# A change to a kernel

A Trainium2 kernel in raw Bass. Each change is traced through the code before it is run; then its result is given, and at the end why.

## The inputs

From the reference program:

~~~python
D_MODEL = 1024
BATCH = 1
SEQ = 128
DEPTH = 2
DEC_BATCH = 1
DEC_SEQ = 1024
PAST_LEN = 128
GRID_W = 64
N_RET_LAYERS = (DEPTH + 1) // 2
N_ATT_LAYERS = DEPTH // 2
HY_W = D_MODEL // 2
HY_EMB = 33
HY_BANDS = (HY_EMB - 1) // 2
HY_FF = 64
HY_TARGET = 1e-2
HY_FAST = 0.3
HY_SLOW = 1.5
RET_W = D_MODEL // 2
RET_HEADS = 4
RET_HEAD_DIM = RET_W // RET_HEADS
RET_CHUNK = 128
DIFF_HEADS = 8
DIFF_HEAD_DIM = D_MODEL // (2 * DIFF_HEADS)
Q_BLOCK = 128
ROPE_BASE = 10000.0
N_EXPERTS = 16
EC_FACTOR = 2
EXPERT_FF = 1024
EVEN_IN = 3 * HY_W + 4 * RET_W
EPS = 1e-6
kernel_name = "hyena_retnet_diffattn_ec_diffusion_step"
~~~

The reference program's inputs, by name, type and shape:

~~~text
x_prompt: float32 [1, 128, 1024]
x_sample: float32 [1, 1024, 1024]
state_ret: float32 [1, 1, 2, 4, 128, 128]
cache_k: float32 [1, 1, 128, 8, 128]
cache_v: float32 [1, 1, 128, 8, 128]
c: float32 [1, 1024]
c_ctx: float32 [1024]
w_mod: float32 [2, 1024, 6144]
b_mod: float32 [2, 6144]
norm1_g: float32 [2, 1024]
norm2_g: float32 [2, 1024]
w_in_even: float32 [1, 1024, 3584]
hy_short_w: float32 [1, 3, 1536]
hy_short_b: float32 [1, 1536]
hy_f1_w: float32 [1, 33, 64]
hy_f1_b: float32 [1, 64]
hy_freq1: float32 [1, 64]
hy_f2_w: float32 [1, 64, 64]
hy_f2_b: float32 [1, 64]
hy_freq2: float32 [1, 64]
hy_f3_w: float32 [1, 64, 2048]
hy_bias: float32 [1, 2, 512]
ret_decay: float32 [1, 2, 4]
w_out_even: float32 [1, 1024, 1024]
w_in_odd: float32 [1, 1024, 3072]
lam_q1: float32 [1, 64]
lam_k1: float32 [1, 64]
lam_q2: float32 [1, 64]
lam_k2: float32 [1, 64]
subln_g: float32 [1, 128]
w_out_odd: float32 [1, 1024, 1024]
moe_router: float32 [2, 1024, 16]
moe_wg: float32 [2, 16, 1024, 1024]
moe_wu: float32 [2, 16, 1024, 1024]
moe_wd: float32 [2, 16, 1024, 1024]
final_g: float32 [1024]
~~~

## The kernel

This version passes the check below. Parts that the changes do not touch are left out, as marked.

~~~python
from contextlib import ExitStack
import itertools
import math
import numpy as np
import concourse.bass as bass
from concourse import mybir
ALU = mybir.AluOpType
ACT = mybir.ActivationFunctionType
AX = mybir.AxisListType
F32 = mybir.dt.float32
I32 = mybir.dt.int32
U32 = mybir.dt.uint32
P = 128
# ... lines 14 to 20 left out
AH = 8
NE = 16
CAPL, CAPC = 2 * LAT // NE, 2 * CTX // NE
# ... lines 24 to 30 left out
def tables():
# ... lines 32 to 38 left out
    for name, f, sg in (("cos", np.cos, np.ones(512)), ("sin", np.sin, side)):
# ... lines 40 to 89 left out
def build(nc, a, out, tab):
    with ExitStack() as ctx:
        def sb(name, shape, dt=F32):
            return ctx.enter_context(nc.sbuf_tensor(name, shape, dt))
        made = {}
        shared = {"n10.": ("n.", 0), "n20.": ("n.", 1), "n11.": ("n.", 2), "n21.": ("n.", 3), "z.": ("n.", 4),
                  "o0.": ("o.", 0), "o1.": ("o.", 1), "e0.": ("e.", 0), "e1.": ("e.", 1),
                  "m0.": ("m.", 0), "m1.": ("m.", 1)}
        adds = {"n.ssq": T, "n.var": 3, "n.std": 3, "n.xn": T, "n.tA": T, "n.tD": T, "n.evA": T, "n.evD": T,
                "n.y": 0, "n.g": 0,
                "o.g": 4, "o.gev": 4, "o.mm": 2 * T, "o.x": 2 * T, "o.x_out": 16 * 8, "o.xn_out": 16 * 8,
                "m.big_free": 1,
                "e.tab": 64, "e.lg": 4, "e.lpart": 3, "e.sub": 1, "e.exp": 1, "e.aff": 1, "e.at": 3, "e.affT": 3,
                "e.aft_out": 16, "e.bc0": 7 * 16, "e.bc1": 8 * 16, "e.oh": NE, "e.ranked": NE, "e.ix": NE,
                "e.pe_ctx": 15, "e.act_ctx": 14, "e.dve_ctx": 4,
                "e.fr": NE, "e.frev": NE, "e.idx": NE, "e.xs0": 8 * 16, "e.xs1": 8 * 16, "e.ti": 2 * NE, "e.te": 2 * NE,
                "e.gu": 8 * NE, "e.sg": 8 * NE, "e.hid": 8 * NE, "e.d": 8 * NE, "e.dn": 8 * NE,
                "e.to": NE, "e.rows": NE, "e.added": 16 * NE, "e.scattered": NE}
        N_SPLIT = 6
        carried = {"e.cast": ("e.pe_ctx", 0), "e.cb": ("e.pe_ctx", 1), "e.cx": ("e.pe_ctx", 5), "e.c0": ("e.pe_ctx", 10),
                   "e.c1": ("e.pe_ctx", 11), "e.cm": ("e.pe_ctx", 13),
                   "e.cbev": ("e.act_ctx", 0), "e.cxev": ("e.act_ctx", 4), "e.c0ev": ("e.act_ctx", 9),
                   "e.c1ev": ("e.act_ctx", 12), "e.coh": ("e.dve_ctx", 0), "e.xctx": ("e.dve_ctx", 2),
                   "a.kt": ("r.kt", T), "a.s": ("r.stmm", 16), "a.t": ("r.sc", T), "a.pv": ("h.x", 8),
# ... lines 114 to 120 stand in the diff
        def common(name):
            head, _, tail = name.partition(".")
            pre, k = shared.get(head + ".", (head + ".", 0))
            name = pre + tail if _ else name
            base, off = carried.get(name, (name, 0))
            return base, off + (k * adds[base] if k else 0), name
        def s(name):
            name = common(name)[0]
            if name not in made:
                made[name] = ctx.enter_context(nc.semaphore(name))
            return made[name]
        ahead = {"e.dn": 1, "e.to": 1, "e.rows": 1, "e.hid": 1, "e.scattered": 1}
        def at(name, value):
            base, off, name = common(name)
            return s(base), value + off + ahead.get(name, 0)
        ring = sb("ring", [P, NS, U])
        hT = sb("hT", [P, DK * NT])
        yT = sb("yT", [P, DK * NT])
        big = sb("big", [P, 2 * T * D])
        misc = sb("misc", [P, 2048])
        ident = sb("ident_sb", [P, P])
        colA = sb("colA", [P, P])
        colB = sb("colB", [P, 80])
        modc = sb("modc", [P, 2, 48, 2])
        amul = sb("amul", [P, 2, 2, 8, 2])
        scond = sb("scond", [P, 8, 2])
# ... lines 147 to 157 left out
        ones = gstf[:, 0:P]
        gmv = gstf[:, 0:72].rearrange("p (j c) -> p j c", c=2)
        ps = ctx.enter_context(nc.psum_tensor("ps", [P, 8, 512], F32))
        def bank(b, n=1):
# ... lines 162 to 173 left out
        def w_units(w, cols):
            return [unit(w[:, c:c + 512].rearrange("(k p) n -> p k n", p=P)) for c in cols]
# ... lines 176 to 201 left out
        swap_unit = unit(None)
        ctx_unit = unit(None)
# ... lines 204 to 206 left out
        def slot(n):
            return ring[:, n % NS, :]
        def landed(eng, n, more=0):
            eng.wait_ge(*at(f"slot{n % NS}_landed", 16 * (n // NS + 1) + more))
        def free(ins, n):
            ins.then_inc(s(f"slot{n % NS}_free"), 1)
# ... lines 213 to 249 left out
        qfb = [yT[:, i:i + 1024].rearrange("p (d n) -> p d n", d=2) for i in (1024, 3072)]
        vdec = yT[:, 2048:3072].rearrange("p (d n) -> p d n", d=2)
        sctx = yT[:, 3072:4096].rearrange("p (d n) -> p d n", d=2)
        bnb = yT[:, 4096:4312].rearrange("p (j c) -> p j c", c=6)
        zT = [big[:, i * 4608:(i + 1) * 4608].rearrange("p (c t) -> p c t", c=4) for i in range(2)]
        vt = [hT[:, 4096:5248], hT[:, 2048:3200]] + [big[:, 13824 + 1152 * (i % 4):14976 + 1152 * (i % 4)] for i in range(2, 8)]
        yb = [big[:, 9216 + 2048 * i:11264 + 2048 * i] for i in range(2)]
        xe = yT[:, 2304:4352].rearrange("p (e f c) -> p e f c", e=4, f=2)
        spec = [hT[:, 2048 * i:2048 * i + 2048].rearrange("p (r f c) -> p r f c", r=4, f=2) for i in range(3)]
        wb = hT[:, 6144:8192].rearrange("p (e f c) -> p e f c", e=4, f=2)
        specc = hT[:, 8192:8704].rearrange("p (b f c) -> p b f c", b=2, f=2)
        xcev = hT[:, 8704:9216].rearrange("p (b f c) -> p b f c", b=2, f=2)
        hbrow = yT[:, 5760:6784].rearrange("p (l n) -> p l n", l=1)
        kctx = misc[:, :].rearrange("p (o f c) -> p o f c", o=2, f=2)
        grow = misc[:, :].rearrange("p (g d) -> p g d", g=2)
        kTa = big[:, 0:9216].rearrange("p (h t) -> p h t", h=AH)
        va = big[:, 9216:18432].rearrange("p (t d) -> p t d", t=T)
        qTa = yTv
        cosT = misc[:, 0:1024]
        sinT = misc[:, 1024:2048]
        eb = hT[:, 0:4608].rearrange("p (b m k) -> p b m k", b=2, m=2)
        aT = hT[:, 4608:5760]
        oh = hT[:, 5760:6784].rearrange("p (t d) -> p t d", t=8)
        cv = hT[:, 6912:7936]
        ohs = [misc[:, 0:1024].rearrange("p (t d) -> p t d", t=8), oh]
# ... lines 275 to 281 stand in the diff
        cxaT = slot(ctx_unit)[:, 2048:3072].rearrange("p (h q) -> p h q", h=AH)
        cxo = slot(ctx_unit)[:, 3072:4096].rearrange("p (h d) -> p h d", h=AH)
        cxnm = gstf[:, 96:112].rearrange("p (m h) -> p m h", m=2)
        cxsum = gstf[:, 112:128].rearrange("p (m h) -> p m h", m=2)
        cxinv = gstf[:, 128:144].rearrange("p (m h) -> p m h", m=2)
        cxssq, cxvar, cxstd, cxr = (gstf[:, 144 + 8 * i:152 + 8 * i] for i in range(4))
        ckrow = misc[:, 0:1024]
        xs = [big[:, i * D:(i + 1) * D] for i in range(2)]
        xsT = [big[:, 4096 + i * 1152:4096 + (i + 1) * 1152].rearrange("p (k c) -> p k c", k=8) for i in range(2)]
        hid = big[:, 6400:7552].rearrange("p (k c) -> p k c", k=8)
        sg = [big[:, 7552 + i * CAP:7552 + (i + 1) * CAP] for i in range(2)]
        orow = [big[:, 9216 + i * D:9216 + (i + 1) * D] for i in range(2)]
        bc = [big[:, 13312 + i * LAT:13312 + (i + 1) * LAT] for i in range(2)]
        xc = hT[:, 0:2048].rearrange("p (e k c) -> p e k c", e=NE, k=DK)
        oc = hT[:, 2048:4096].rearrange("p (d n) -> p d n", d=DK)
        octr = hT[:, 4096:6144].rearrange("p (g d) -> p g d", g=2)
        gc = hT[:, 6144:6400]
        gcT = hT[:, 6400:6656].rearrange("p (g n) -> p g n", g=2)
        ohc = hT[:, 6656:6912]
        cmp_ = hT[:, 6912:8448]
        cntc = hT[:, 8448:8480].rearrange("p (a e) -> p a e", a=2)
        rankc = hT[:, 8480:8496]
        aff = yT[:, 0:144].rearrange("p (t e) -> p t e", t=T)
        affm = yT[:, 144:288].rearrange("p (t e) -> p t e", t=T)
        affT = yT[0:NE, 512:512 + NT]
# ... lines 307 to 328 left out
        for i in range(2):
            start_plan += [("sine", i, 0), ("mod", next(mods), 0)]
        for o in range(2):
            for j in range(2 * T):
                start_plan.append(("tap", o, j))
                if j % 6 in (1, 5):
                    start_plan.append(("mod", next(mods), 0))
            start_plan.append(("sum", o, 0))
            for j in range(9):
                start_plan.append(("dft", o, j))
                if j % 4 < (3, 2)[o] and j < 8:
                    start_plan.append(("mod", next(mods), 0))
# ... lines 341 to 353 left out
        for p, sp_ in split.items():
            sp_["sums"] = [slot(n)[:, 2048 * i:2048 * i + 2048].rearrange("p (k t) -> p k t", k=4)
                           for n in held[p][:2] for i in range(2)]
        split["p."]["last_sum"] = [v.rearrange("p (k t) -> p k t", k=2) for v in split["p."]["last_sum"]]
        def quadrant(n, o, d):
            return slot(n).rearrange("p (k n) -> p k n", k=DK)[:, 4 * d:4 * d + 4, 256 * o:256 * o + 256]
# ... lines 360 to 369 left out
        steps = [(h, q) for h in range(AH) for q in range(8)]
# ... lines 371 to 393 left out
        def _(sp):
            def first(dst, src, name):
                sp.dma_start(dst, src).then_inc(s(name), 16)
            def load(n):
                src, ready = units[n]
                if n in held["p."][2:] + held["q."][2:]:
                    sp.sem_inc(s(f"slot{n % NS}_landed"), 16)
# ... lines 401 to 403 left out
                if n >= NS:
                    sp.wait_ge(*at(f"slot{n % NS}_free", n // NS))
                if src is None:
                    sp.sem_inc(s(f"slot{n % NS}_landed"), 16)
                    return
                dst = slot(n) if len(src.shape) == 2 else slot(n).rearrange("p (k n) -> p k n", k=src.shape[1])
                sp.dma_start(dst, src).then_inc(s(f"slot{n % NS}_landed"), 16)
            def experts(l):
                base = exp_units[l]
                def pair(i, last):
                    for ee in range(2):
                        for j in range(6):
                            n = base + 6 * ee + j
                            sp.wait_ge(*at(f"slot{n % NS}_free", n // NS + 3 * i))
                            sp.dma_start(slot(n).rearrange("p (k n) -> p k n", k=DK),
                                         expert_src(l, 2 * i + ee, j).rearrange("(k p) n -> p k n", p=P)
                                         ).then_inc(s(f"slot{n % NS}_landed"), 16)
# ... lines 421 to 450 left out
        def _(pool):
            def ld(dst, src, name):
                pool.dma_start(dst, src).then_inc(s(name), 16)
            pool.sem_inc(s("e.scattered"), ahead["e.scattered"])
            both = a["hy_f3_w"][0].rearrange("p (o d c) -> p o d c", o=2, d=2)
            for to in (slice(0, 64), slice(64, P)):
                ld(f3w[to], both[:, :, 0, :], "c.small")
                ld(f3b[to], both[:, :, 1, :], "c.small")
            ld(f1w[:, 64:P], a["hy_f1_w"][0], "c.small")
            ld(f2w[:, 64:P], a["hy_f2_w"][0], "c.small")
            for i, name in enumerate(("hy_f1_b", "hy_freq1", "hy_f2_b", "hy_freq2")):
                ld(fcol[64:P, i:i + 1], a[name][0].rearrange("(p o) -> p o", o=1), "c.small")
            ld(small[:, :], tab["small"], "c.small")
            ld(cdft[:, :, :], tab["ctx_dft"], "c.small")
            pool.wait_ge(*at("c.rows", 16 * 9))
            pool.wait_ge(*at("f.in", 16 * 7))
            ld(fwd_c, tab["fwd_cos"], "f.dft")
            ld(fwd_s, tab["fwd_sin"], "f.dft")
            pool.wait_ge(*at("f.sin", 2))
            ld(hbrow, a["hy_bias"].rearrange("l o c -> l (o c)").partition_broadcast(P), "f.hb")
            def load_x(src_l, src_c, tiles=range(T)):
                for t in tiles:
                    src = src_l[t * P:(t + 1) * P, :] if t < 8 else src_c
                    ld(X[:, t, :], src, f"x{t}.landed")
            for o in range(2):
                if o == 1:
                    load_x(a["x_sample"][0], a["x_prompt"][0], (8, 7, 6, 5))
                for u in range(4):
                    kt, f = u // 2, u % 2
                    pool.wait_ge(*at("f.spec", 9 * o + 2 * u + 2))
# ... lines 481 to 485 left out
                pool.wait_ge(*at("f.spec", 9 * (o + 1)))
# ... lines 487 to 491 left out
            ld(rtab, tab["decay"], "r.tab")
            ld(dk[:, 0:1, :], a["ret_decay"].rearrange("o d h -> o (d h)").partition_broadcast(P), "r.tab")
            for i, name in enumerate(("lam_q1", "lam_k1", "lam_q2", "lam_k2")):
                ld(lamv[:, i:i + 1, :], a[name].partition_broadcast(P), "r.tab")
# ... lines 496 to 502 left out
            for d, dst in ((0, sfwd), (1, sbwd[:, 7, :])):
                ld(dst.rearrange("p (h n) -> p h n", h=RH),
# ... lines 505 to 510 left out
            ld(zT[0][:, 0, :], ud[0], "h.u0")
            ld(zT[0][:, 1:4, :], ud[1:4].rearrange("c p t -> p c t"), "h.u0b")
            ld(zT[1], ud[4:8].rearrange("c p t -> p c t"), "h.u1")
            ld(kctx, kcd, "h.kctx")
            def hyena():
                ch = Chain(pool, "pool.chain")
                tt = nc.gpsimd.tensor_tensor
                def context(i):
# ... lines 519 to 533 left out
                    tt(gs_, gs_, t1, ALU.add).then_inc(s("h.cs"), 1)
                    pool.wait_ge(*at("h.cs", i + 1))
                context(0)
                for i in range(8):
                    if i < 7:
                        context(i + 1)
                    if 2 <= i < 6:
# ... lines 541 to 543 left out
                        ld(zT[1][:, i - 2, :], ud[8 + i - 2], "h.u2")
            hyena()
            def after_mixer(l):
# ... lines 547 to 549 left out
                for tiles in by_three:
# ... lines 551 to 555 left out
                    if tiles[0] == 6:
                        pool.wait_ge(*at(f"o{l}.mm", 18))
                        m = f"e{l}."
                        ld(rw.rearrange("p (k e) -> p k e", k=DK),
                           a["moe_router"][l].rearrange("(k p) e -> p k e", p=P), m + "tab")
                        ld(pick, tab["pick"], m + "tab")
                        ld(lower, tab["lower"], m + "tab")
                        ld(iota, tab["iota"], m + "tab")
# ... lines 564 to 595 left out
                    pool.indirect_dma_start(
                        out=xd, out_offset=bass.IndirectOffsetOnAxis(ap=idx[:, e % 2, 0:1], axis=0), in_=orow[e % 2],
                        in_offset=None, compute_op=ALU.add).then_inc(s(m + "added"), 16)
                    pool.wait_ge(*at(m + "added", 16 * e + 16))
                    pool.sem_inc(s(m + "scattered"), 1)
            after_mixer(0)
            experts(0)
            load_x(xd, None, range(8))
            pool.wait_ge(*at("e0.xctx", 2))
            pool.dma_start(xcd, X[:, 8, :]).then_inc(s("x8.stored"), 16)
            ld(misc[:, 0:2048].rearrange("p (a n) -> p a n", a=2), tab["rope"], "a.rope")
            def swap_halves(h):
                b = h % 2
                if h >= 2:
                    pool.wait_ge(*at("a.s", 2 * 8 * (h - 1)))
                for lo in (0, 64):
                    to, of = slice(lo, lo + 64), slice(64 - lo, 128 - lo)
                    ld(qTs[b][to, :], qTa[of, h, 0:LAT], f"a.sw{b}")
                    ld(kTs[b][to, :], kTa[of, h, 512:LAT], f"a.sw{b}")
            pool.wait_ge(*at("q.rope", 16))
            landed(pool, swap_unit)
            swap_halves(0)
            ld(ckrow, a["cache_k"][0, 0].rearrange("t h d -> t (h d)"), "a.ck")
            swap_halves(1)
            pool.wait_ge(*at("a.kctx", 2))
# ... lines 621 to 626 stand in the diff
            pool.wait_ge(*at("q.mm", mm_of("q.", len(odd_jobs) - 1)))
            ld(cv, a["cache_v"][0, 0].rearrange("t h d -> t (h d)"), "a.cv")
            def norm_head(ch, h):
                pool.wait_ge(*at("a.var", h + 1))
                x, y, w = gstf[:, 48:56], gstf[:, 60:68], gstf[:, 72:80]
                tt = nc.gpsimd.tensor_tensor
                ch(nc.gpsimd.tensor_scalar(y.bitcast(I32), y.bitcast(I32), -1.0, float(0x5f3759df), ALU.mult, ALU.add))
                for _ in range(4):
                    ch(tt(w, y, y, ALU.mult))
                    ch(tt(w, w, x, ALU.mult))
                    ch(nc.gpsimd.tensor_scalar(w, w, -0.5, 1.5, ALU.mult, ALU.add))
                    ch(tt(y, w, y, ALU.mult))
                r = y.rearrange("p (t o) -> p t o", o=1).to_broadcast([P, 8, P])
                tt(ohs[h % 2], ohs[h % 2], r, ALU.mult).then_inc(s("a.on"), 1)
                pool.wait_ge(*at("a.on", h + 1))
            roots = Chain(pool, "pool.roots")
            for h in range(2, AH):
                swap_halves(h)
                norm_head(roots, h - 2)
            norm_head(roots, AH - 2)
            pool.wait_ge(*at("m1.big_free", 1))
            pool.wait_ge(*at("x8.stored", 16))
            load_x(xd, xcd)
            norm_head(roots, AH - 1)
            after_mixer(1)
            experts(1)
            ld(misc[:, 0:1024].rearrange("p (o d) -> p o d", o=1),
# ... lines 654 to 662 left out
        def _(pe):
# ... lines 664 to 668 left out
            tr(ps[:, 0, 0:P], big[:, 0:P], ident[:, :]).then_inc(s("c.colT"), 1)
            tr(ps[:, 1, 0:73], big[0:73, P:2 * P], ident[0:73, 0:73]).then_inc(s("c.colT"), 1)
            pe.wait_ge(*at("c.cols", 2))
# ... lines 672 to 680 left out
            pe.wait_ge(*at("c.scond", 1))
            pe.wait_ge(*at("mod.zero", 1))
            sel = small[:, 12:14].rearrange("p (o c) -> p o c", o=1).to_broadcast([P, 48, 2])
            def mod_rows(n):
                landed(pe, mod_units[n])
                pe.wait_ge(*at("mod.rowev", n)) if n else None
                w = slot(mod_units[n]).rearrange("p (k n) -> p k n", k=DK)
                for k in range(DK):
                    g = k % 4
                    i = mm(ps[32 * g:32 * g + 2, 6, :], scond[:, k, :], w[:, k, :],
                           start=k < 4, stop=k >= 4, tile_position=(0, 32 * g))
                i.then_inc(s("mod.rows"), 1)
            def mod_cols(n):
                pe.wait_ge(*at("mod.rowev", n + 1))
                if n:
                    pe.wait_ge(*at("mod.colev", n))
                for j in range(4):
                    i = tr(ps[:, 7, P * j:P * j + P], mrow[n % 2][:, j * P:(j + 1) * P], ident[:, :])
                i.then_inc(s("mod.cols"), 1)
            def sums(o):
                pe.wait_ge(*at("f.acc", 9 * (o + 1)))
                for g in range(2):
                    i = mm(ps[:, 4 + g, :], ones, facc[:, g, :], start=True, stop=True)
                i.then_inc(s("f.sum"), 1)
            for kind, o, j in start_plan:
                if kind == "sine":
                    sine_layer(o)
                elif kind == "tap":
# ... lines 709 to 712 left out
                    if d == 0:
                        if j >= 4 or o:
                            pe.wait_ge(*at("f.taps", max(18 * o + j - 2, 18 * o)))
                        if o and j in (0, 2):
                            pe.wait_ge(*at("f.spec", 7 + j // 2))
                    rows = slice(64 * d, 64 * d + 64)
                    mm(ps[:, j % 4, :], h2T[rows, t * P:(t + 1) * P], f3w[rows, o, :],
                       start=True, stop=True, tile_position=(64 * d, 0)).then_inc(s("f.h3"), 1)
                elif kind == "mod":
# ... lines 722 to 724 left out
                elif kind == "dft":
# ... lines 726 to 733 left out
                    if j >= 3:
                        pe.wait_ge(*at("f.spec", 9 * o + j - 2))
# ... lines 736 to 765 left out
            def job(p, jobs, j):
                n, kind, c = jobs[j]
                landed(pe, n)
# ... lines 769 to 771 left out
                w = slot(n).rearrange("p (k n) -> p k n", k=DK)
# ... lines 773 to 781 left out
            def split_unit(p, u):
# ... lines 783 to 788 left out
                def released(g):
# ... lines 790 to 795 left out
                    else:
                        pe.wait_ge(*at("t.acc", 5 * (sp_["first"] + pu) + i - 1))
# ... lines 798 to 810 left out
                landed(pe, n)
                if u >= 2:
                    pe.wait_ge(*at(p + "ev", ev0 - 5))
                w = slot(n).rearrange("p (k n) -> p k n", k=DK)
# ... lines 815 to 828 left out
            def norm_project(p, groups, pj, jobs, per, behind={}):
# ... lines 830 to 853 left out
                pe.wait_ge(*at("t.acc", sums - 1))
                for k in range(plain + 4 * len(units_), len(jobs)):
                    if k == plain + 4 * len(units_) + 1:
                        pe.wait_ge(*at("t.acc", sums))
# ... lines 858 to 880 left out
            def forward(i):
                o = i // 4
                v = vt[i].rearrange("p (t c) -> p t c", t=T)
                landed(pe, hy_units[o][0])
                w = slot(hy_units[o][0]).rearrange("p (f t k) -> p f t k", f=2, t=8)
# ... lines 886 to 964 left out
            def hyena():
                def back(i):
                    o = i // 4
                    pe.wait_ge(*at("h.cs", i + 1))
# ... lines 969 to 972 left out
                    landed(pe, hy_units[o][3])
                    w = slot(hy_units[o][3]).rearrange("p (f k t) -> p f k t", f=2, k=2)
                    if i:
                        pe.wait_ge(*at("h.yev", i))
                    pe.wait_ge(*at("h.spec", i + 1))
                    g = spec[i % 3]
# ... lines 979 to 984 left out
                def give_back(name, n, count):
                    pe.wait_ge(*at(name, count))
                    pe.sem_inc(s(f"slot{n % NS}_free"), 1)
# ... lines 988 to 1014 left out
            def out_part(l, j, ks, first, last):
                n = (oute_units, outo_units)[l][j % 2]
                landed(pe, n)
                w = slot(n).rearrange("p (k n) -> p k n", k=DK)
# ... lines 1019 to 1023 left out
            def out_project(l, us):
                p = f"o{l}."
                for j in range(2 * T):
                    if j >= 4:
                        pe.wait_ge(*at(p + "x", j - 3))
                    out_part(l, j, range(DK) if j >= 4 else (range(4), (AH - 1,))[l], j >= 4, True)
                pe.wait_ge(*at(p + "mm", 2 * T))
                for n in us:
                    pe.sem_inc(s(f"slot{n % NS}_free"), 1)
                pe.wait_ge(*at(p + "x", 2 * T))
                pe.wait_ge(*at(p + "gev", 4))
            def experts(l):
# ... lines 1036 to 1038 left out
                for j in range(3):
                    for k in range(DK):
                        g, wide = k % 4, 32 if k < 4 else NE
                        i = mm(ps[32 * g:32 * g + wide, j, 0:384], rw[:, NE * k:NE * k + wide],
                               hTv[:, k, 384 * j:384 * (j + 1)], start=k < 4, stop=k >= 4, tile_position=(0, 32 * g))
# ... lines 1044 to 1066 left out
                def find(b):
                    for t in range(8):
                        g = t % 4
                        i = mm(ps[32 * g:32 * g + 2, 7, 0:P], tg[:, b, t, :], onehot[:, t, :],
                               start=t < 4, stop=t >= 4, tile_position=(0, 32 * g))
# ... lines 1072 to 1096 left out
                for e in range(NE):
                    b = e % 2
                    n0 = base + 6 * e
                    w = [slot(n0 + j).rearrange("p (k n) -> p k n", k=DK) for j in range(6)]
                    more = e + 1 < NE
                    for f in range(8):
                        ug, uu = n0 + 2 * (f // 4), n0 + 2 * (f // 4) + 1
                        if f % 4 == 0:
                            landed(pe, ug)
                            landed(pe, uu)
# ... lines 1107 to 1119 left out
                        if f == 7 and not more:
# ... lines 1121 to 1124 left out
                            i.then_inc(s(m + "c0"), 1)
# ... lines 1126 to 1139 left out
                    for d in range(8):
                        ud_ = n0 + 4 + d // 4
                        if d % 4 == 0:
                            landed(pe, ud_)
# ... lines 1144 to 1176 left out
            def context_scores():
                pe.wait_ge(*at("q.ev", ev_of("q.", T + 15)))
                for h in range(AH):
                    for m in range(2):
                        near = slice(64 * m, 64 * m + 64)
                        i = mm(ps[:, 1 + 3 * m + h // 4, (h % 4) * P:(h % 4 + 1) * P], qTa[near, h, LAT:NT],
                               kTa[near, h, LAT:NT], start=True, stop=True, tile_position=(64 * m, 0))
                i.then_inc(s("a.cs"), 1)
            def context_keys():
                for h in range(AH):
                    i = tr(ps[:, 6 + h // 4, (h % 4) * P:(h % 4 + 1) * P], kTa[:, h, LAT:NT], ident[:, :])
                i.then_inc(s("a.kt"), 1)
            def context_turn():
                landed(pe, ctx_unit)
                pe.wait_ge(*at("a.kctx", 2))
                pe.wait_ge(*at("a.ca", 1))
                for h in range(AH):
                    i = tr(ps[:, 6 + h // 4, (h % 4) * P:(h % 4 + 1) * P], cxe[:, 0, h, :], ident[:, :])
                i.then_inc(s("a.ct"), 1)
            def context_values():
                pe.wait_ge(*at("a.ctev", 2))
                pe.wait_ge(*at("q.ev", ev_of("q.", T + 16)))
                for h in range(AH):
                    i = mm(ps[:, 1 + h // 4, (h % 4) * P:(h % 4 + 1) * P], cxaT[:, h, :], va[:, 8, h * P:(h + 1) * P],
                           start=True, stop=True)
                i.then_inc(s("a.cv_mm"), 1)
            def cached_keys():
                pe.wait_ge(*at("a.ck", 16))
                for h in range(AH):
                    i = tr(ps[:, 4 + h // 4, (h % 4) * P:(h % 4 + 1) * P], ckrow[:, h * P:(h + 1) * P], ident[:, :])
                i.then_inc(s("a.kt"), 1)
            def context_out():
                pe.wait_ge(*at("a.con", 1))
                for h in range(AH):
# ... lines 1211 to 1217 stand in the diff
                    h, q = steps[n]
                    if n:
                        pe.wait_ge(*at("a.e", 2 * (n - 1) + m + 1))
# ... lines 1221 to 1233 stand in the diff
                        for t in range(min(nt, 8)):
                            if t == 4 and oev:
                                pe.wait_ge(*at("a.oev", oev))
                            i = tr(ps[:, 6 + t // 4, (t % 4) * P:(t % 4 + 1) * P], src(t), ident[:, :])
                            if t % 4 == 3 or t == nt - 1:
                                i.then_inc(s("a.t"), 1)
                    if ninth and nt == 9:
                        pe.wait_ge(*at("a.tev", before + 1))
                        tr(ps[:, 6, 0:P], src(8), ident[:, :]).then_inc(s("a.t"), 1)
                for n in range(2):
                    for m in range(2):
                        scores(n, m)
                done = 0
                for n, (h, q) in enumerate(steps):
                    nt = 9
                    if n + 2 < len(steps):
                        scores(n + 2, 0)
                    pe.wait_ge(*at("a.a", n + 1))
                    if n + 1 == len(steps):
                        pe.sem_inc(s(f"slot{swap_unit % NS}_free"), 1)
                    if n:
                        pe.wait_ge(*at("a.oev", n))
                    probs = lambda t: eb[:, n % 2, 0, t * P:(t + 1) * P]
                    turn(probs, done, nt, ninth=False)
                    if n + 2 < len(steps):
# ... lines 1259 to 1277 left out
                for j in range(4):
                    out_part(1, j, range(AH - 1), True, False)
# ... lines 1280 to 1282 left out
                pe.wait_ge(*at("a.on", AH))
                turn(lambda t: ohs[(AH - 1) % 2][:, t, :], done, 8)
                pe.wait_ge(*at("a.tev", head_tev[-1]))
            pe.wait_ge(*at("f.spec", 18))
            pe.wait_ge(*at("mod.colev", len(mod_units)))
# ... lines 1288 to 1301 left out
        def _(act):
            act.sem_inc(s("e.dn"), ahead["e.dn"])
            A = nc.scalar.activation
            def give_back(n):
                act.sem_inc(s(f"slot{n % NS}_free"), 1)
            act.wait_ge(*at("c.cols", 2))
            A(scond[:, :, :].rearrange("p k g -> p g k"), colB[:, 57:73].rearrange("p (g k) -> p g k", g=2),
              ACT.Silu).then_inc(s("c.scond"), 1)
            for kind, o, j in start_plan:
# ... lines 1311 to 1313 left out
                elif kind == "tap":
                    act.wait_ge(*at("f.taps", 18 * o + j + 1))
                    if T * o + j // 2 >= 2:
                        act.wait_ge(*at("f.acc", T * o + j // 2 - 1))
                    A(habs[(2 * T * o + j) % 4], FS[:, j // 2, j % 2, :], ACT.Abs).then_inc(s("f.abs"), 1)
                elif kind == "mod":
                    act.wait_ge(*at("mod.rows", o + 1))
                    give_back(mod_units[o])
                    if o >= 2:
                        act.wait_ge(*at("mod.cols", o - 1))
                    A(mrow[o % 2], ps[:, 6, :], ACT.Copy).then_inc(s("mod.rowev"), 1)
# ... lines 1325 to 1372 left out
            def even_job(j):
# ... lines 1374 to 1379 left out
                if j < 18 and j % 2 == 0:
                    i = A(vtok[:, t, :], ps[:, b, :], ACT.Copy)
                elif j < 18:
                    i = A(gtok[:, t, :], ps[:, b, :], ACT.Silu)
                else:
# ... lines 1385 to 1387 left out
                    i = A(raw[c % 2].rearrange("p (g t) -> p g t", g=3), three, ACT.Copy)
# ... lines 1389 to 1392 left out
            def odd_job(j):
# ... lines 1394 to 1400 left out
                A(va[:, t, u * 512:(u + 1) * 512], ps[:, b, :], ACT.Copy).then_inc(s("q.ev"), 1)
            def split_rows(p, u):
# ... lines 1403 to 1407 left out
                A(sp_["out"][u][:, :, LAT:NT], ps[:, 6 + u % 2, :].rearrange("p (c t) -> p c t", c=4), ACT.Copy, scale=sc
                  ).then_inc(s(p + "ev"), 1)
                for i, corners in enumerate((((0, 1), (1, 1)), ((1, 0), (0, 0)))):
                    b = pair(p, 7 * u + i)
                    act.wait_ge(*at(p + "mm", done + 2 + i))
                    for o, t in corners:
                        ins = A(corner(p, u, o, t), ps[:, b:b + 2, :], ACT.Copy, scale=sc)
# ... lines 1415 to 1421 left out
            def turned(i):
                for u, n in enumerate((512, 512, P)):
# ... lines 1424 to 1427 left out
                    A(vt[i][:, 512 * u:512 * u + n], ps[:, 6 + u % 2, 0:n], ACT.Copy).then_inc(s("h.vtev"), 1)
# ... lines 1429 to 1431 left out
            def upper_half(i):
# ... lines 1433 to 1435 left out
                A(yb[i % 2][:, 1024:2048].rearrange("p (r n) -> p r n", r=2), ps[:, 2:4, :], ACT.Copy
                  ).then_inc(s("h.xh"), 1)
            def context(i):
                act.wait_ge(*at("h.cx", i + 1))
                if i >= 2:
                    act.wait_ge(*at("h.cs", i - 1))
                A(xcev[:, i % 2], ps[:, 7, 0:2 * P].rearrange("p (f c) -> p f c", f=2), ACT.Copy).then_inc(s("h.cxev"), 1)
            def retention():
                for t in range(T):
                    act.wait_ge(*at("r.kt", t + 1))
                    A(ktok[:, t, :], ps[:, 6 + t % 2, :], ACT.Copy).then_inc(s("r.ktev"), 1)
                for c in range(T):
                    act.wait_ge(*at("r.o", c + 1))
                    act.wait_ge(*at("r.vd", min(9 + c + 1, 16)))
                    A(vtok[:, c, :], ps[:, 4 + c % 2, :], ACT.Copy).then_inc(s("r.oev"), 1)
# ... lines 1451 to 1454 left out
                for t in range(T):
                    act.wait_ge(*at("r.ot", t + 1))
                    A(yTv[:, 4:8, t * P:(t + 1) * P], ps[:, 6 + t % 2, :].rearrange("p (h n) -> p h n", h=RH),
                      ACT.Copy).then_inc(s("r.otev"), 1)
            def hyena():
                def convolved(i):
# ... lines 1461 to 1463 left out
                    A(dst[:, LAT:NT], ps[:, 6, 0:P], ACT.Copy).then_inc(s("h.ycev"), 1)
                    act.wait_ge(*at("h.y", i + 1))
                    A(dst[:, 0:LAT].rearrange("p (m r) -> p r m", r=4),
                      ps[:, 4:6, :].rearrange("p b (r m) -> p (b r) m", r=2), ACT.Copy).then_inc(s("h.yev"), 1)
# ... lines 1468 to 1470 left out
                for i in range(8):
# ... lines 1472 to 1474 left out
                    if i == 6:
                        act.wait_ge(*at("h.cs", 8))
                        gate_rows(0)
                    convolved(i)
            def gate_rows(l):
                for g in range(2):
                    for half in range(2):
                        act.wait_ge(*at(f"o{l}.g", 2 * g + half + 1))
                        A(grow[:, g, half * 512:(half + 1) * 512], ps[:, 4 + half if l else 7, :], ACT.Copy
                          ).then_inc(s(f"o{l}.gev"), 1)
            def experts(l):
                m = f"e{l}."
                base = exp_units[l]
                for j in range(3):
                    act.wait_ge(*at(m + "lg", j + 1))
                    A(lpart[:, 384 * j:384 * (j + 1)], ps[:, j, 0:384], ACT.Copy).then_inc(s(m + "lpart"), 1)
                act.wait_ge(*at(m + "sub", 1))
                A(affm, affm, ACT.Exp).then_inc(s(m + "exp"), 1)
                for g in range(3):
                    act.wait_ge(*at(m + "at", g + 1))
                    w = 512 if g < 2 else P
                    A(affT[:, 512 * g:512 * g + w], ps[0:NE, 1 + g, 0:w], ACT.Copy).then_inc(s(m + "affT"), 1)
                for g in range(4):
                    act.wait_ge(*at(m + "cb", g + 1))
                    A(ctxb[:, 4 * g:4 * g + 4, :], ps[:, g, :].rearrange("p (e n) -> p e n", e=4), ACT.Copy
                      ).then_inc(s(m + "cbev"), 1)
                def found_out(e):
                    act.wait_ge(*at(m + "fr", e + 1))
                    A(found_rows, ps[:, 7, 0:P], ACT.Copy).then_inc(s(m + "frev"), 1)
# ... lines 1504 to 1513 left out
                for e in range(NE):
# ... lines 1515 to 1528 left out
                    if e == NE - 1:
                        act.wait_ge(*at(m + "c0", 1))
                        A(gcT, ps[:, 7, 0:2 * P].rearrange("p (g n) -> p g n", g=2), ACT.Copy).then_inc(s(m + "c0ev"), 1)
                        for h in range(2):
                            A(octr[:, 0, 512 * h:512 * h + 512], ps[:, h, :], ACT.Copy).then_inc(s(m + "c0ev"), 1)
                    act.wait_ge(*at(m + "to", e))
                    for d in range(8):
                        act.wait_ge(*at(m + "d", 8 * e + d + 1))
                        if d % 4 == 3:
                            give_back(base + 6 * e + 4 + d // 4)
                        A(outT[:, d, :], ps[:, 3 + d % 2, 0:CAPL], ACT.Copy,
                          scale=modc[:, l, 40 + d, 0:1])
                        A(oc[:, d, CAPC * e:CAPC * e + CAPC], ps[:, 3 + d % 2, CAPL:CAP], ACT.Copy,
                          scale=modc[:, l, 40 + d, 1:2]).then_inc(s(m + "dn"), 1)
                for h in range(2):
                    act.wait_ge(*at(m + "c1", h + 1))
                    A(octr[:, 1, 512 * h:512 * h + 512], ps[:, h, :], ACT.Copy).then_inc(s(m + "c1ev"), 1)
            def context_exps():
                landed(act, ctx_unit)
                act.wait_ge(*at("a.cnm", 2))
                for m in range(2):
                    for h in range(AH):
                        i = A(cxe[:, m, h, :], ps[:, 1 + 3 * m + h // 4, (h % 4) * P:(h % 4 + 1) * P], ACT.Exp,
                              bias=cxnm[:, m, h:h + 1], accum_out=cxsum[:, m, h:h + 1])
                i.then_inc(s("a.ce"), 1)
            def context_turned():
                act.wait_ge(*at("a.ct", 1))
                for g in range(2):
                    A(cxaT[:, 4 * g:4 * g + 4, :], ps[:, 6 + g, :].rearrange("p (h n) -> p h n", h=4), ACT.Copy
                      ).then_inc(s("a.ctev"), 1)
            def kept_keys():
                act.wait_ge(*at("a.kt", 1))
                for g in range(2):
                    A(kcrow[:, g * 512:(g + 1) * 512], ps[:, 6 + g, :], ACT.Copy).then_inc(s("a.kctx"), 1)
# ... lines 1563 to 1571 stand in the diff
            def context_out():
                act.wait_ge(*at("a.ct", 2))
                for g in range(2):
                    A(yTv[:, 4 * g:4 * g + 4, LAT:NT], ps[:, 6 + g, :].rearrange("p (h n) -> p h n", h=4), ACT.Copy,
                      scale=lamc[:, 6:7]).then_inc(s("a.ctev"), 1)
            def attention():
                def exps(n):
                    h, q = steps[n]
                    w = NT
                    if n >= 2:
                        act.wait_ge(*at("a.tev", tev_of[n - 2]))
                    for m in range(2):
                        act.wait_ge(*at("a.nm", 2 * n + m + 1))
                        c = (n % 4) * 8
                        A(eb[:, n % 2, m, 0:w], bank(3 * m, 3)[:, 0:w], ACT.Exp,
                          bias=gstf[:, c + 2 + m:c + 3 + m], accum_out=gstf[:, c + 4 + m:c + 5 + m]
                          ).then_inc(s("a.e"), 1)
                def evacuate(dst, before, nt, **kw):
                    for g in range((nt + 3) // 4):
                        w = min(512, nt * P - 512 * g)
                        act.wait_ge(*at("a.t", before + g + 1))
                        A(dst(512 * g, w), ps[:, 6 + g % 2, 0:w], ACT.Copy, **kw).then_inc(s("a.tev"), 1)
                exps(0)
                exps(1)
                done = 0
# ... lines 1597 to 1607 left out
                evacuate(lambda o, w: yTv[:, AH - 1, o:o + w], done, 8, scale=lamc[:, 6:7])
            act.wait_ge(*at("f.dftmm", 18))
            norm("n10.", 0, 0, lambda t: at(f"x{t}.landed", 16), at_first, even_rows)
# ... lines 1611 to 1620 left out
            norm("n11.", 1, 0, lambda t: at(f"x{t}.landed", 48) if t < 8 else at("e0.xctx", 2),
# ... lines 1622 to 1635 left out
            norm("z.", None, 0, lambda t: at(f"x{t}.landed", 80) if t < 8 else at("e1.xctx", 2))
        @block.vector
        def _(dve):
# ... lines 1639 to 1643 left out
            ms(ones, 1.0).then_inc(s("f.ones"), 1)
            ms(ps[:, 6, :], 0.0).then_inc(s("mod.zero"), 1)
            dve.wait_ge(*at("c.colT", 2))
            cp(colA[:, :], ps[:, 0, 0:P]).then_inc(s("c.cols"), 1)
            cp(colB[:, 0:73], ps[:, 1, 0:73]).then_inc(s("c.cols"), 1)
# ... lines 1649 to 1662 left out
            def add_taps(o, t):
# ... lines 1664 to 1668 left out
                tt(facc[:, g, :], h0, facc[:, g, :], ALU.add).then_inc(s("f.acc"), 1)
                dve.wait_ge(*at("f.acc", k + 1))
# ... lines 1671 to 1674 left out
            def mod_columns(n):
                l, u = n // 12, n % 12
                dve.wait_ge(*at("mod.cols", n + 1))
# ... lines 1678 to 1680 left out
                tt(modc[:, l, 4 * u:4 * u + 4, :], tmp16[:, 0:4, :], bm.to_broadcast([P, 4, 2]), ALU.add
                   ).then_inc(s("mod.colev"), 1)
# ... lines 1683 to 1687 left out
            def in_order():
                late = None
                for step in start_plan:
# ... lines 1691 to 1697 left out
                    if step[0] == "mod" and late:
# ... lines 1699 to 1701 left out
            for kind, o, j in in_order():
# ... lines 1703 to 1706 left out
                elif kind == "mod":
# ... lines 1708 to 1722 left out
                else:
# ... lines 1724 to 1727 left out
                    if j == 8:
# ... lines 1729 to 1733 left out
                        tt(fstagec[:, 0, :], fstagec[:, 0, :], hb, ALU.add).then_inc(s("f.spec"), 1)
                        dve.wait_ge(*at("f.spec", 9 * o + 9))
# ... lines 1736 to 1739 left out
                    if j % 2 == 0:
# ... lines 1741 to 1744 left out
                        tt(edif, ftmp[:, 0, :], ftmp[:, 1, :], ALU.subtract).then_inc(s("f.spec"), 1)
                    else:
# ... lines 1747 to 1752 left out
                        i.then_inc(s("f.spec"), 1)
                    dve.wait_ge(*at("f.spec", 9 * o + j + 1))
            mod_columns(len(mod_units) - 1)
            dve.wait_ge(*at("mod.colev", len(mod_units)))
# ... lines 1757 to 1808 left out
            def split_sums(p, n1, u, fill):
# ... lines 1810 to 1813 left out
                def add(i, corners):
# ... lines 1815 to 1819 left out
                    ins.then_inc(s("t.acc"), 1)
                    dve.wait_ge(*at("t.acc", 5 * before + i - 1))
                if u == 0:
                    dve.wait_ge(*at(n1 + "evA", T))
                    dve.wait_ge(*at(n1 + "evD", T))
                    for m in held[p][:2]:
                        landed(dve, m)
# ... lines 1827 to 1881 left out
            def short_conv():
                for c in range(12):
# ... lines 1884 to 1889 left out
                    for lo, hi in ((0, LAT), (LAT, NT)):
                        i = stt(u[:, lo + 1:hi], r[:, lo:hi - 1], w[0], u[:, lo + 1:hi], ALU.mult, ALU.add)
                    ch(i)
                    for lo, hi in ((0, LAT), (LAT, NT)):
                        i = stt(u[:, lo:hi - 1], r[:, lo + 1:hi], w[2], u[:, lo:hi - 1], ALU.mult, ALU.add)
# ... lines 1895 to 1969 left out
            def hyena():
                dve.wait_ge(*at("r.sctx_out", 32))
                def item(i):
# ... lines 1973 to 1985 left out
                    landed(dve, n)
                    K = slot(n).rearrange("p (k e f c) -> p k e f c", k=2, e=4, f=2)[:, i % 2]
# ... lines 1988 to 1994 left out
                    if i % 2:
                        dve.sem_inc(s(f"slot{n % NS}_free"), 1)
# ... lines 1997 to 2008 left out
                def sums(i):
                    y2, g = yb[i % 2].rearrange("p (g e f c) -> p g e f c", g=2, e=2, f=2), spec[i % 3]
# ... lines 2011 to 2021 left out
                    tt(g[:, 3, 1], wb[:, 2, 1], wb[:, 3, 0], ALU.subtract).then_inc(s("h.spec"), 1)
                    dve.wait_ge(*at("h.spec", i + 1))
# ... lines 2024 to 2030 left out
            def out_project(l):
                p = f"o{l}."
                dve.wait_ge(*at(p + "gev", 4))
                for t in range(T):
                    g = int(t == 8)
                    dve.wait_ge(*at(f"x{t}.landed", 16 * (2 + 2 * l if t < 8 else 2 + l)))
# ... lines 2037 to 2043 left out
            def experts(l):
# ... lines 2045 to 2084 left out
                def context_ranks(g):
                    e0, n = ctx_groups[g]
                    es = slice(e0, e0 + n)
                    cols = slice(e0 * CAPC, (e0 + n) * CAPC)
# ... lines 2089 to 2091 left out
                    oh3 = ohc[:, cols].rearrange("p (e c) -> p e c", e=n)
# ... lines 2093 to 2100 left out
                    tt(gc[:, cols].rearrange("p (e c) -> p e c", e=n), oh3, to_all(mine, CAPC), ALU.mult
# ... lines 2102 to 2167 left out
            def context_attention():
                landed(dve, ctx_unit)
                dve.wait_ge(*at("a.cs", 1))
                for m in range(2):
                    nc.vector.tensor_reduce(cxnm[:, m, :], ps[:, 1 + 3 * m:3 + 3 * m, :].rearrange("p b (h k) -> p (b h) k", h=4),
                                            AX.X, ALU.max, negate=True).then_inc(s("a.cnm"), 1)
                dve.wait_ge(*at("a.ce", 1))
# ... lines 2175 to 2177 left out
                for h in range(AH):
                    i = stt(cxe[:, 0, h, :], cxe[:, 1, h, :], cxr[:, h:h + 1], cxe[:, 0, h, :], ALU.mult, ALU.add)
                i.then_inc(s("a.ca"), 1)
                dve.wait_ge(*at("a.ca", 1))
                dve.wait_ge(*at("a.cv_mm", 1))
                dve.wait_ge(*at("a.kctx_out", 16))
                for h in range(AH):
                    i = ts(cxo[:, h, :], ps[:, 1 + h // 4, (h % 4) * P:(h % 4 + 1) * P], cxinv[:, 0, h:h + 1], None, ALU.mult)
                ch(i)
                for h in range(AH):
# ... lines 2188 to 2192 left out
                tt(cxo, cxo, cxr.rearrange("p (h o) -> p h o", o=1).to_broadcast([P, AH, P]), ALU.mult
                   ).then_inc(s("a.con"), 1)
            def attention():
# ... lines 2196 to 2237 left out
                dve.wait_ge(*at("a.on", AH))
# ... lines 2239 to 2265 left out
_OUTS = [(1, CTX, D), (1, LAT, D), (1, 1, 2, RH, P, P), (1, 1, CTX, AH, P), (1, 1, CTX, AH, P)]
# ... lines 2267 to 2281 left out
~~~

## The check

Each version is built for the chip and then run in the instruction-level simulator with its race detector on. The run must end, and the outputs must be finite and agree with the reference within bounds. A version can fail by a data race, a semaphore race, a deadlock, NaN or inf, wrong values, a read of memory that it has not written, or a refusal by the build. The simulator fills memory that was never written with NaN and refuses most reads of bytes that still belong to an earlier tile. The race detector takes semaphore waits and drains, with what follows from them, as order. Queue order serves between TensorE's matmuls and transposes, except in the row-tile case below; on another engine it does not order a compute instruction's write after an earlier compute instruction's read, whatever the distance. It also counts as data races, when nothing orders them, two engines on one PSUM bank and 32-partition quadrant, reads included; two matmuls from different row tiles of one tiling mode into one bank and quadrant; and two Pool instructions in which different Q7 cores both read or both write the same 16 partitions, the cores being counted from each operand's start partition. A wait on an engine's compute instruction covers its earlier compute instructions. Most reads of SBUF or PSUM bytes last written under another tensor's name are refused, padding included.

## Change 1, to the kernel above

~~~diff
--- before.py
+++ after.py
@@ -114,7 +114,7 @@
                    "a.ckT": ("r.ktev", T), "a.tev": ("r.oev", T), "a.e": ("h.vtev", 24), "h.xt": ("f.h3", 36), "h.cx": ("f.abs", 36), "h.cs": ("f.acc", 18), "f.f3w": ("f.ones", 1),
                    "h.Y": ("f.taps", 36), "h.uw": ("f.dftmm", 18), "h.yc": ("f.sum", 2), "h.xh": ("f.fold", 2),
                    "h.cxev": ("p.u", 12), "h.ycev": ("f.arg", 2), "h.yev": ("f.sin", 2), "h.u0b": ("f.hb", 16),
-                   "t.w": ("f.spec", 18), "t.h": ("f.ones", 2), "t.acc": ("c.colT", 2), "a.cs": ("c.colT", 2 + 5 * N_SPLIT), "a.cnm": ("c.cols", 2), "a.ce": ("c.scond", 1), "a.ca": ("mod.zero", 1),
+                   "t.w": ("f.spec", 18), "t.h": ("f.ones", 2), "t.acc": ("c.colT", 2), "a.c0": ("h.z", 8), "a.cs": ("c.colT", 2 + 5 * N_SPLIT), "a.cnm": ("c.cols", 2), "a.ce": ("c.scond", 1), "a.ca": ("mod.zero", 1),
                    "a.ct": ("mod.rows", 24), "a.ctev": ("mod.rowev", 24), "a.cv_mm": ("mod.cols", 24),
                    "a.con": ("mod.colev", 24), "a.cvar": ("f.h12", 2), "a.cstd": ("r.da", 7),
                    "a.nm": ("r.sm", T), "a.a": ("r.qf", 8), "a.oev": ("r.on", T), "a.var": ("r.var", 1)}
@@ -275,7 +275,8 @@
         swap = slot(swap_unit)[:, 0:3072].rearrange("p (b n) -> p b n", b=2)
         kTs = [swap[:, b, 0:512] for b in range(2)]
         qTs = [swap[:, b, 512:1536] for b in range(2)]
-        ckT = slot(swap_unit)[:, 3072:4096].rearrange("p (h t) -> p h t", h=AH)
+        ckT, ckTs = (slot(swap_unit)[:, 3072 + 512 * i:3584 + 512 * i].rearrange("p (h t) -> p h t", h=AH) for i in range(2))
+        ckother = slot(ctx_unit)[:, 0:512].rearrange("p (h t) -> p h t", h=AH)
         junk2 = hT[:, 6784:6912]
         cxe = slot(ctx_unit)[:, 0:2048].rearrange("p (m h k) -> p m h k", m=2, h=AH)
         kcrow = slot(ctx_unit)[:, 3072:4096]
@@ -621,6 +622,10 @@
             pool.dma_start(out[3][0, 0].rearrange("t h d -> t (h d)"), kcrow).then_inc(s("a.kctx_out"), 16)
             pool.wait_ge(*at("q.ev", ev_of("q.", T + 16)))
             pool.dma_start(out[4][0, 0].rearrange("t h d -> t (h d)"), va[:, 8, :]).then_inc(s("out"), 16)
+            pool.wait_ge(*at("a.ckT", 2))
+            for lo in (0, 64):
+                ld(ckTs[lo:lo + 64], ckother[64 - lo:128 - lo], "a.ck")
+            pool.wait_ge(*at("a.ck", 48))
             pool.wait_ge(*at("a.kctx_out", 16))
             pool.wait_ge(*at("a.ctev", 4))
             pool.sem_inc(s(f"slot{ctx_unit % NS}_free"), 1)
@@ -1211,7 +1216,7 @@
                     i = tr(ps[:, 6 + h // 4, (h % 4) * P:(h % 4 + 1) * P], cxo[:, h, :], ident[:, :])
                 i.then_inc(s("a.ct"), 1)
             def attention():
-                pe.wait_ge(*at("a.ckT", 2))
+                pe.wait_ge(*at("a.ck", 48))
                 pe.wait_ge(*at("a.ctev", 4))
                 pe.wait_ge(*at("q.rope", 16))
                 def scores(n, m):
@@ -1221,13 +1226,16 @@
                     pe.wait_ge(*at(f"a.sw{h % 2}", 64 * (h // 2 + 1)))
                     near, far = slice(64 * m, 64 * m + 64), slice(64 - 64 * m, 128 - 64 * m)
                     own, other = qTa[near, h, q * P:(q + 1) * P], qTs[h % 2][far, q * P:(q + 1) * P]
+                    mm(ps[:, 3 * m + 2, 0:64], own, ckT[near, h, :], start=True, stop=True,
+                       tile_position=(64 * m, 0)).then_inc(s("a.c0"), 1)
                     for c in (0, 256):
+                        mm(ps[:, 3 * m + 1, c:c + 256], other, kTs[h % 2][far, c:c + 256],
+                           start=True, stop=True, tile_position=(64 - 64 * m, 0))
                         mm(ps[:, 3 * m, c:c + 256], own, kTa[near, h, c:c + 256],
                            start=True, stop=True, tile_position=(64 * m, 0))
-                        mm(ps[:, 3 * m + 1, c:c + 256], other, kTs[h % 2][far, c:c + 256],
-                           start=True, stop=True, tile_position=(64 - 64 * m, 0))
-                    mm(ps[:, 3 * m + 2, 0:P], own, ckT[near, h, :],
-                       start=True, stop=True, tile_position=(64 * m, 0)).then_inc(s("a.s"), 1)
+                    pe.wait_ge(*at("a.c0", 2 * n + m + 1))
+                    mm(ps[:, 3 * m + 2, 64:P], other, ckTs[far, h, :],
+                       start=True, stop=True, tile_position=(64 - 64 * m, 0)).then_inc(s("a.s"), 1)
                 def turn(src, before, nt, first=True, ninth=True, oev=None):
                     if first:
                         pe.wait_ge(*at("a.tev", before))
@@ -1563,9 +1571,11 @@
             def cached_keys():
                 act.wait_ge(*at("a.kt", 2))
                 landed(act, swap_unit)
+                landed(act, ctx_unit)
                 for g in range(2):
-                    A(ckT[:, 4 * g:4 * g + 4, :], ps[:, 4 + g, :].rearrange("p (h n) -> p h n", h=4), ACT.Copy
-                      ).then_inc(s("a.ckT"), 1)
+                    keys = ps[:, 4 + g, :].rearrange("p (h n) -> p h n", h=4)
+                    A(ckT[:, 4 * g:4 * g + 4, :], keys[:, :, 0:64], ACT.Copy)
+                    A(ckother[:, 4 * g:4 * g + 4, :], keys[:, :, 64:P], ACT.Copy).then_inc(s("a.ckT"), 1)
             def context_root():
                 act.wait_ge(*at("a.cvar", 1))
                 A(cxstd, cxvar, ACT.Sqrt).then_inc(s("a.cstd"), 1)
~~~

### Trace

1. Hunks in order.
 - `carried` gains `"a.c0": ("h.z", 8)`, a new name on an existing semaphore.
 - `ckT` shrinks to swap slot columns 3072:3584 as [P,8,64]. `ckTs` takes 3584:4096, and `ckother` takes columns 0:512 of the ctx slot.
 - Pool gains a wait on `a.ckT` 2, two DMAs from `ckother` to `ckTs` on `a.ck`, and a wait for 48.
 - PE `attention` waits for `a.ck` 48 instead of `a.ckT` 2.
 - `scores` issues the cached keys as two 64-column matmuls in bank 3m+2, with an `a.c0` wait between, and swaps the two matmuls inside the `c` loop.
 - ACT `cached_keys` writes two pieces per group and adds `landed(act, ctx_unit)`.

2. Semaphore `a.c0`: are its counts right? `common("a.c0")` gives base `h.z`, offset 8. The calls run scores(0,0), (0,1), (1,0), (1,1), then (2,0) and so on. Each increments once and waits for `2 * n + m + 1`. First trip: count 8+1, wait 9. For (1,0): count 11, wait 8+2+0+1 = 11. Last, n=63, m=1: count 8+128, wait 136. The waiter is PE, and no increment of the pair after n,m can be issued before the wait, so only the intended one can satisfy it. The offset needs `h.z` to total exactly 8 before attention. Its increments are in left-out lines. The printed hyena loops run eight items, which fits 8, but that total cannot be confirmed here.

3. Semaphore `a.ck`: it has no entry in `carried`, so it stands alone. The `ckrow` load adds 16 and the two new loads bring it to 48. PE `cached_keys` waits for 16. Can a later DMA fill that 16? The new loads are issued only after Pool passes `a.ckT` 2, which needs ACT `cached_keys`, which waits for `a.kt` 2 from PE's `cached_keys`, itself behind the 16. The first load has fully landed by then. Sharing one semaphore between the two new DMAs is harmless, since only the full 48 is awaited; the Trainium skill's DMA page warns about intermediate counts, and none is used.

4. Does Pool's new wait close a cycle? Pool needs `a.ckT` 2. ACT needs `a.kt` 2, `landed` for both slots, and PE needs `a.ck` 16, issued by `ld(ckrow, ...)` above. The DVE chain behind `a.con` needs `a.kctx_out`, whose DMA is issued before the new wait. What Pool now delays is the ctx slot's release, the `cv` load and `swap_halves(2)`. The `swap_halves(2)` call waits for `a.s` 16, hence attention itself. At its start PE attention needs `a.ck` 48, `a.ctev` 4, `q.rope` 16 and, for head 0's scores, `a.sw0` 64, filled by `swap_halves(0)` earlier. None of these needs anything Pool does after the new block. The call order of the ACT and PE helpers is left out, but they must finish before attention in any case. No cycle shows.

5. Are the `ckother` bytes free? They cover `cxe[:, 0, 0:4, :]` (4 × 128 = 512 columns). Readers and writers of `cxe[:, 0]`: ACT `context_exps`; DVE's `stt` ending in `a.ca`; PE `context_turn`, behind `a.ca` and read before `a.ct` 1. ACT's new write follows `a.kt` 2, so it is safe if PE's `cached_keys` comes after `context_turn`, or ACT's call comes after `context_turned`. The call sites are left out. What the printed lines say: `context_keys` makes the first `a.kt` and `cached_keys` the second. `cached_keys` writes banks 4 and 5, which `context_exps` reads, yet waits for nothing but `a.ck`. The order over those banks must therefore come from earlier PE waits, and `context_turn`'s wait on `a.ca` supplies it. `ckrow` also waits for `q.rope` 16, late in the phase. This points to the safe order without proving it. DVE's later square pass over `cxo` has its scratch operand in lines left out; `cxo` itself sits at 3072:4096, clear of `ckother`, and `cxaT` at 2048:3072 is clear as well.

6. The move of halves. ACT's two writes per group end with the increment on the `ckother` write, so the wait for 2 covers all four. DMA sends `ckother[64:128]` to `ckTs[0:64]` and the reverse: [64,8,64] on both sides, partition in dim 0. `ckTs` ends at column 4096, beyond `swap`'s 3072, so `kTs` and `qTs` are untouched. Pool has `landed(pool, swap_unit)` already. The ctx slot is freed only after `a.ck` 48, so its next load cannot overwrite `ckother` during the copy. PE frees the swap slot only at the last step, after `a.a`, by which time the last scores are consumed.

7. Contraction check, m=0. `own` is `qTa[0:64]` with `ckT[0:64]`, keys 0..63, columns 0:64. `other` is `qTs[64:128]`, filled from `qTa[0:64]`; `ckTs[64:128]` came from `ckother[0:64]`, keys 64..127, columns 64:128. Both contract the same 64 feature rows, and the 128 columns remain in key order for the value product. For m=1 the halves exchange symmetrically. Operands start at partitions 0 or 64, matching `tile_position`.

8. Row tiles and banks. In bank 3m+2 the first matmul uses row tile 64m and the last uses 64-64m. The PSUM page of the Trainium skill says different row tiles may not share a bank at once, so queue order is not enough. `pe.wait_ge(*at("a.c0", 2 * n + m + 1))` waits for the first one's completion before the last is issued. Inside the loop, bank 3m+1 only sees 64-64m and bank 3m only 64m, so swapping their order changes nothing. The second `start=True` in bank 3m+2 clears bits, not data, and neither group accumulates afterwards.

9. Reuse of bank 3m+2 by the next step: scores(1,0) writes it with row tile 0 after the previous row tile 64. `a.e` 1 is awaited first, and ACT's exp followed `a.nm`, which consumes the scores published by `a.s`. At n=0 there is no `a.e` wait: banks 4 and 5 were last read by ACT `cached_keys`. Removing PE's direct wait on `a.ckT` leaves the path ACT, `a.ckT`, Pool, the DMAs, `a.ck` 48, PE, which orders those reads and also the `ckT` writes. `a.s` sits on the final matmul; a wait on it covers the earlier ones.

10. Weighing. The riskiest new access is ACT's write of `ckother` over `cxe[:, 0]`; `context_turn` running before `a.kt` 2 would close it, on an order that the printed waits favour. The riskiest PSUM access, two row tiles in bank 3m+2, is closed by the `a.c0` wait. What remains uncertain is the total on `h.z` (a hang if short, a lost order if over) and the unseen call order (a race). No printed line shows a fault, so the forecast is a pass.

Verdict before the run: it passes the check (chance of passing: 80 in 100).

### Result

The version passed the check. It also gave the right result on a Trainium2 chip.

## Why change 1 passed

A near version failed with a data race:

~~~text
PsumBankConflict: PSUM bank conflict (core 0): PE WRITE(ps) and the earlier PE WRITE(ps) both use PSUM bank 2, partitions 0-31, and nothing orders them: the earlier instruction is PE instruction #6303 and engine PE is only synchronized with PE instructions through #6302. PSUM collision: two Tensor Engine matmuls from different row tiles (stationary operands at SBUF partitions 0 and 64, tiling mode 64x128) write the same PSUM bank quadrant (partitions 0-127 and 0-127) without ordering. The PE array runs different row tiles of one tiling mode concurrently; on trn2 this is NRT error 1004 (PSUM_COLLISION) at 4 or more fp32 columns per matmul and silently wrong sums at 1-2 columns.
[cut]
~~~

From that version to this one:

~~~diff
--- before.py
+++ after.py
@@ -115,5 +115,5 @@
                    "h.Y": ("f.taps", 36), "h.uw": ("f.dftmm", 18), "h.yc": ("f.sum", 2), "h.xh": ("f.fold", 2),
                    "h.cxev": ("p.u", 12), "h.ycev": ("f.arg", 2), "h.yev": ("f.sin", 2), "h.u0b": ("f.hb", 16),
-                   "t.w": ("f.spec", 18), "t.h": ("f.ones", 2), "t.acc": ("c.colT", 2), "a.cs": ("c.colT", 2 + 5 * N_SPLIT), "a.cnm": ("c.cols", 2), "a.ce": ("c.scond", 1), "a.ca": ("mod.zero", 1),
+                   "t.w": ("f.spec", 18), "t.h": ("f.ones", 2), "t.acc": ("c.colT", 2), "a.c0": ("h.z", 8), "a.cs": ("c.colT", 2 + 5 * N_SPLIT), "a.cnm": ("c.cols", 2), "a.ce": ("c.scond", 1), "a.ca": ("mod.zero", 1),
                    "a.ct": ("mod.rows", 24), "a.ctev": ("mod.rowev", 24), "a.cv_mm": ("mod.cols", 24),
                    "a.con": ("mod.colev", 24), "a.cvar": ("f.h12", 2), "a.cstd": ("r.da", 7),
@@ -1227,5 +1227,6 @@
                     near, far = slice(64 * m, 64 * m + 64), slice(64 - 64 * m, 128 - 64 * m)
                     own, other = qTa[near, h, q * P:(q + 1) * P], qTs[h % 2][far, q * P:(q + 1) * P]
-                    mm(ps[:, 3 * m + 2, 0:64], own, ckT[near, h, :], start=True, stop=True, tile_position=(64 * m, 0))
+                    mm(ps[:, 3 * m + 2, 0:64], own, ckT[near, h, :], start=True, stop=True,
+                       tile_position=(64 * m, 0)).then_inc(s("a.c0"), 1)
                     for c in (0, 256):
                         mm(ps[:, 3 * m + 1, c:c + 256], other, kTs[h % 2][far, c:c + 256],
@@ -1233,4 +1234,5 @@
                         mm(ps[:, 3 * m, c:c + 256], own, kTa[near, h, c:c + 256],
                            start=True, stop=True, tile_position=(64 * m, 0))
+                    pe.wait_ge(*at("a.c0", 2 * n + m + 1))
                     mm(ps[:, 3 * m + 2, 64:P], other, ckTs[far, h, :],
                        start=True, stop=True, tile_position=(64 - 64 * m, 0)).then_inc(s("a.s"), 1)
~~~

The riskiest place is bank `3 * m + 2`. The change writes it from two row tiles in one call of `scores`: `own` against `ckT[near, h, :]` at `64 * m`, then `other` against `ckTs[far, h, :]` at `64 - 64 * m`. The kernel before the change wrote that bank with a single matmul, so the call mixed no row tiles there.

The rule is in the skill page on PSUM, and the message repeats it: different row tiles of one tiling mode may not access one bank at the same time, and software must order them. Queue order is not enough. The four matmuls of the `c` loop between the two add no wait.

The near version lacked only the `a.c0` entry, the `.then_inc(s("a.c0"), 1)` and the `pe.wait_ge(*at("a.c0", 2 * n + m + 1))`. Its message names PSUM bank 2, which is `3 * m + 2` at m=0, with stationary operands at partitions 0 and 64. It names no source lines, but the pair is likely these two matmuls.

In this version the first matmul increments `a.c0` on completion and PE waits for it before issuing the second. The simulator and a Trainium2 chip both passed; no chip run of the near version is shown.

The trace in hindsight. Step 8 decided it: it found the two row tiles in bank 3m+2, named the PSUM rule and closed the case with the `a.c0` wait, which is exactly what the near version lacked. Step 2's counts hold when recounted: 9 first, 11 for (1,0), 136 last.



Two steps rested on left-out lines. Step 2 could not see that `h.z` totals 8, and step 5 could not see the call order of `cached_keys` and `context_turn`. The pass settles both for the simulator, with no hang and no race found. Step 9's chain through `a.nm` also uses DVE lines that are not printed.

To carry over. When a change splits a matmul so that two row tiles of one tiling mode write one PSUM bank and quadrant, look for a completion wait or an explicit drain between the two matmuls; queue order and unrelated matmuls in between do not order them.
